# A change to a kernel

A Trainium2 kernel in raw Bass. Each change is traced through the code before it is run; then its result is given, and at the end why.

## The inputs

From the reference program:

~~~python
D_MODEL = 1024
BATCH = 1
SEQ = 256
DEPTH = 2
N_A = DEPTH // 2
N_B = DEPTH - N_A
H_A = 16
NOPE_A = 64
ROPE_A = 32
V_A = 64
Q_LORA = 768
KV_LORA = 256
WIDTH_A = H_A * V_A
QBLOCK = 128
H_B = 16
HD_B = 64
WIDTH_B = H_B * HD_B
MOBA_BLOCK = 256
MOBA_TOPK = 3
QCHUNK = 8
THETA = 10000.0
LN_EPS = 1e-5
RMS_EPS = 1e-6
ALPHA = (2 * DEPTH) ** 0.25
BETA = (8 * DEPTH) ** (-0.25)
DEPTH_2 = 1
EPS = 1e-6
GRID_W = 64
D_MIX = D_MODEL
GLA_HEADS = 4
GLA_DK = 64
GLA_DV = 128
GLA_KEY_WIDTH = GLA_HEADS * GLA_DK
GLA_WIDTH = GLA_HEADS * GLA_DV
GLA_GATE_RANK = 16
GLA_GATE_NORM = 16.0
GLA_CHUNK = 64
ATT_HEADS = 8
ATT_KV_HEADS = 2
ATT_HEAD_DIM = 64
ATT_WIDTH = ATT_HEADS * ATT_HEAD_DIM
ATT_KV_WIDTH = ATT_KV_HEADS * ATT_HEAD_DIM
Q_BLOCK = 128
ROPE_THETA = 10000.0
N_GROUPS = 8
EXPERTS_PER_GROUP = 8
N_EXPERTS = N_GROUPS * EXPERTS_PER_GROUP
TOP_K = 2
D_EXPERT = 512
MOE_BLOCK = 128
D_IN = 2336
_drawn_inputs = setup_inputs
def setup_inputs(seed=0):
    out = dict(first_inputs(seed))
    for name, value in second_inputs(seed + 1).items():
        if name != "x":
            out[name + "_2"] = value
    return out
def setup_inputs(seed=0):
    import zlib
    import numpy as np
    out = dict(_drawn_inputs(seed))
    spreads = {}
    factors = {'mla_q_norm': 8.0,
     'mla_kv_norm': 8.0,
     'gla_up_fwd_bias_2': 3.324,
     'gla_up_bwd_bias_2': 2.951,
     'gla_out_gain_2': 6.815,
     'q_norm_gain_2': 3.028,
     'k_norm_gain_2': 4.171,
     'att_out_gain_2': 3.177,
     'norm2_gain_2': 2.891,
     'b_group_2': 6.954,
     'b_expert_2': 8.0,
     'final_gain_2': 2.834}
    for name, (base, spread) in spreads.items():
        noise = np.random.default_rng([zlib.crc32(name.encode()), seed]).standard_normal(out[name].shape)
        drawn = base * np.exp(spread * noise) if base else spread * noise
        out[name] = __import__('jax').numpy.asarray(drawn.astype(out[name].dtype))
    for name, factor in factors.items():
        out[name] = (out[name] * factor).astype(out[name].dtype)
    return out
~~~

## The kernel

This version passes the check below. Parts that the changes do not touch are left out, as marked.

~~~python
from contextlib import ExitStack
import numpy as np
import concourse.bass as bass
from concourse import mybir
ALU = mybir.AluOpType
ACT = mybir.ActivationFunctionType
AX = mybir.AxisListType
F32 = mybir.dt.float32
F32R = mybir.dt.float32r
BF16 = mybir.dt.bfloat16
I32 = mybir.dt.int32
P = 128
D = 1024
SEQ = 256
TILES = SEQ // P
# ... lines 16 to 20 left out
HD = 64
# ... lines 22 to 30 left out
QH, KVH = 8, 2
NG, EPG = 8, 8
NE = NG * EPG
# ... lines 34 to 38 left out
BIG = 1e30
# ... lines 40 to 42 left out
SLOT = 4096
LAG = 2
BLOCKS = (
    [("mla_w_in", 8, a, n) for a, n in ((0, 512), (512, 512), (1024, 416), (1440, 320), (1760, 320))]
# ... lines 47 to 65 stand in the diff
        JOBS += [(_name, b, t) for b in range(_n) for t in range(TILES)]
JOB = {job: n for n, job in enumerate(JOBS)}
# ... lines 68 to 81 stand in the diff
GATE_TURNED_AT = {7: 0, 11: 1, 15: 2}
KV_ORDER = [(way, step) for step in range(SEQ // 64 - 1) for way in range(2)]
RSQRT = {}
_at = 0
for _n, (_name, _w) in enumerate((("mla", 4), ("ln0t0", 1), ("ln0t1", 1), ("ln1t0", 1), ("ln1t1", 1),
# ... lines 87 to 93 left out
def shape_constants():
# ... lines 95 to 106 left out
    row, col = np.floor(tok / 64).astype(f), (tok % 64).astype(f)
# ... lines 108 to 112 left out
    src, dst = i[:, None], i[None, :]
    same = (src // CHUNK) == (dst // CHUNK)
    fwd, bwd = same & (src <= dst), same & (src >= dst)
    mid_f, mid_b = same & (src % CHUNK <= CHUNK // 2 - 1), same & (src % CHUNK >= CHUNK // 2)
    out = {
        "ident": np.eye(P),
        "ones": np.ones((P, P)),
        "tri": src <= dst,
        "cum_fwd": np.concatenate([fwd.astype(f) - mid_f, fwd], 1),
# ... lines 122 to 128 stand in the diff
        "desc": np.tile(np.arange(NE, 0, -1), (P, 1)),
    }
    return {k: np.ascontiguousarray(v, dtype=f) for k, v in out.items()}
def const_layout():
    at, out = 0, {}
# ... lines 134 to 137 left out
def build(nc, t):
    where, const_cols = const_layout()
    with ExitStack() as ctx:
        def sb(name, shape, dt=F32):
            return ctx.enter_context(nc.sbuf_tensor(name, shape, dt))
        def sem(name):
            return ctx.enter_context(nc.semaphore(name))
        bank = [ctx.enter_context(nc.psum_tensor(f"bank{i}", [P, 512], F32)) for i in range(8)]
# ... lines 146 to 158 left out
        consts = sb("consts", [P, const_cols])
# ... lines 160 to 166 left out
        def within_spare(name, shape, at, dt=F32):
            return nc.alloc_sbuf_tensor_at(name, shape, dt, offset=spare_at + 4 * at)
        gate = within_spare("gate", [P, TILES, D], 0)
        probs = within_spare("probs", [P, 4, 256], 2048)
        probs_t = within_spare("probs_t", [P, 2, 256], 3072)
        att_kv = within_spare("att_kv", [P, TILES, 256], 3584)
        pair_probs = within_spare("pair_probs", [P, 2, 512], 2048)
        pair_probs_t = [within_spare(f"pair_probs_t{n}", [P, 512], at) for n, at in enumerate((3072, 3584, SLOT + 2752))]
        latent_row = within_spare("latent_row", [P, D], 3072)
# ... lines 176 to 181 stand in the diff
        val = sb("val", [P, TILES, D])
        stage_at = aligned()
        stage = sb("stage", [P, 4, 512])
        early_down = nc.alloc_sbuf_tensor_at("early_down", [P, SLOT], F32, offset=val_at)
# ... lines 186 to 198 left out
        small = sb("small", [P, 512])
# ... lines 200 to 211 left out
        def const(name):
            a, n = where[name]
            return consts[:, a:a + n]
        ident = const("ident")
# ... lines 216 to 286 left out
        block_landed = [sem(f"block_landed{i}") for i in range(FRONT)]
        proj_in_psum = sem("proj_in_psum")
# ... lines 289 to 294 stand in the diff
        rsqrt_done = sem("rsqrt_done")
        sumsq_done = sem("sumsq_done")
# ... lines 297 to 299 left out
        scores_in_psum = sem("scores_in_psum")
        max_done = sem("max_done")
        probs_done = sem("probs_done")
# ... lines 303 to 385 left out
        UNITS_A = UNITS_B = H * TILES
        UNITS_G = QH * TILES
        UNIT0 = {"a": 0, "b": UNITS_A, "g": UNITS_A + UNITS_B}
# ... lines 389 to 395 left out
        def pair_bank(p):
            if p < PAIRS // 2:
                return score_bank[p % 4]
            return (score_bank[0], score_bank[1], score_bank[3])[(p - PAIRS // 2) % 3]
# ... lines 400 to 450 left out
        def _(sp):
# ... lines 452 to 479 left out
            for b, (name, kc, first, n) in enumerate(BLOCKS):
# ... lines 481 to 486 left out
                dst = ring[:, slot_of(b), 0:kc * n].rearrange("p (c n) -> p c n", c=kc)
# ... lines 488 to 616 left out
        def _(pool):
# ... lines 618 to 650 left out
        def _(act):
            def split_first(i):
                w, _, hi = quarter_of(i)
# ... lines 654 to 670 left out
            def load_row(dst, src, signal):
                act.dma_start(dst, src.rearrange("(a n) -> a n", a=1).to_broadcast([P, src.shape[0]])).then_inc(
# ... lines 673 to 676 left out
            def start_job(job):
                act.wait_ge(proj_in_psum, JOB[job] + 1)
                return proj_bank[JOB[job] % 2]
# ... lines 680 to 687 left out
            def split_hi(b, piece, chunks=range(4)):
                k, w, _, hi = piece_of(b, piece)
# ... lines 690 to 703 left out
            def split_whole(b):
                for piece in range(2):
                    split_hi(b, piece)
            def drained(jobs, ahead=None):
                for job in jobs:
                    if ahead is not None:
                        pieces = (job[2],) if ahead == 1 else range(2) if job[2] == 0 else ()
                        for piece in pieces:
                            split_hi(split_ahead(block_of(job), ahead), piece)
                    yield job, start_job(job)
            split_whole(1)
            for job, src in drained([("mla_w_in", 0, tile) for tile in range(TILES)]):
# ... lines 716 to 719 left out
            for job, src in drained([("mla_w_in", 1, tile) for tile in range(TILES)], 1):
# ... lines 721 to 726 left out
            for (_, _, tile), src in drained([("mla_w_in", 2, tile) for tile in range(TILES)], 1):
# ... lines 728 to 744 left out
            for (_, _, tile), src in drained([("mla_w_in", 3, tile) for tile in range(TILES)], 1):
# ... lines 746 to 749 left out
            for (_, _, tile), src in drained([("mla_w_in", 4, tile) for tile in range(TILES)]):
# ... lines 751 to 775 left out
            neg_max = small[:, 336:336 + 80]
# ... lines 777 to 792 left out
            def softmax_pairs(kind):
                for p in range(PAIRS):
                    if kind == "b" and 12 <= p < 14:
                        for chunks in (range(2), range(2, 4)):
                            split_hi(block_of(("w_in_2", 0, 0)), p - 12, chunks)
                    keys = keys_of(heads_of(p)[1])
                    act.wait_ge(max_done, UNIT0[kind] + 2 * p + 2)
                    if p >= 2:
# ... lines 801 to 807 stand in the diff
                        mixed_to_hi(kind, p // 4 - 2)
                mixed_to_hi(kind, 2)
            def softmax_units():
                for u in range(UNITS_G):
                    head_squares(u)
                    n = UNIT0["g"] + u
                    act.wait_ge(max_done, n + 1)
                    if u >= 4:
                        act.wait_ge(tr_in_psum, TR["att_g"] + u - 4 + 1)
                    nc.scalar.activation(probs[:, u % 4, :], score_bank[u % 4][:, 0:SEQ], ACT.Exp,
                                         bias=neg_max[:, n:n + 1], accum_out=row_sum[:, n:n + 1]).then_inc(
# ... lines 819 to 836 left out
            def take_heads(job, index, scale=1.0):
                nc.scalar.mul(stage[:, index, :], start_job(job)[:], scale).then_inc(proj_in_sbuf, 1)
# ... lines 839 to 841 left out
            take_heads(("moba_w_kv", 0, 0), 0)
            stream_hi("x1", 1)
# ... lines 844 to 853 stand in the diff
                    split_whole(block_of(("moba_w_in", 2, 0)))
                src = start_job(("moba_w_in", b, tile))
                nc.scalar.mul(stage[:, n, :], src[:], SCALE_B).then_inc(proj_in_sbuf, 1)
# ... lines 857 to 870 stand in the diff
            act.wait_ge(out_in_psum, OUT0["b"] + 4)
            split_whole(block_of(("w_in_2", 1, 0)))
# ... lines 873 to 876 left out
            def norm1(tile):
                n, a, _ = RSQRT[f"norm1t{tile}"]
# ... lines 879 to 891 left out
            act.wait_ge(proj_in_sbuf, JOB["moba_w_o", 1, 1] + 1)
# ... lines 893 to 900 left out
            for tile in range(TILES):
# ... lines 902 to 905 left out
                nc.scalar.activation(log, log, ACT.Ln, bias=const("ones")[:, 0:1]).then_inc(decay_log, 1)
# ... lines 907 to 911 left out
            for tile in range(TILES):
                at = slice(tile * P, tile * P + P)
                for way in range(2):
# ... lines 915 to 920 left out
                    nc.scalar.activation(k_out[:, tile, way, :], out_bank[n % 2][:, 0:GW], ACT.Exp,
                                         scale=1 / 16).then_inc(cum_exp, 1)
# ... lines 923 to 928 left out
            for tile in range(TILES):
                src = start_job(("w_in_2", 4, tile))
                nc.scalar.activation(gate[:, tile, 0:512], src[:], ACT.Silu, scale=norm1(tile)).then_inc(
# ... lines 932 to 939 left out
            for tile in range(TILES):
                act.wait_ge(proj_in_sbuf, JOB["w_out_2", 1, tile] + 1)
                squares(res[:, tile, :], 186 + tile, unused).then_inc(sumsq_done, 1)
                n, a, _ = RSQRT[f"norm2t{tile}"]
# ... lines 944 to 990 left out
            n, a, _ = RSQRT["finalt1"]
# ... lines 992 to 994 left out
        def _(dve):
# ... lines 996 to 1010 left out
            def drain(dst, gain=None, rows=P, width=512):
# ... lines 1012 to 1032 left out
            def split_lo(b, pieces=(0, 1), chunks=range(4)):
                for piece in pieces:
                    k, w, lo, hi = piece_of(b, piece)
                    dve.wait_ge(hi_ready, k + 1)
                    n = BLOCKS[b][3]
                    if BLOCKS[b][0] != "w_in_2":
                        if len(chunks) < 4:
                            at = slice(n * chunks[0], n * (chunks[-1] + 1))
                            w, lo, hi = w[:, at], lo[:, at], hi[:, at]
                        last = nc.vector.tensor_tensor(lo, w, hi.bitcast(F32), ALU.subtract)
                    else:
                        for c in chunks:
                            gain = gain_cols[:, GAIN_N1 + 4 * piece + c:GAIN_N1 + 4 * piece + c + 1]
                            at = slice(n * c, n * c + n)
                            last = nc.vector.scalar_tensor_tensor(lo[:, at], w[:, at], gain, hi[:, at].bitcast(F32),
                                                                  ALU.mult, ALU.subtract)
                    if chunks[-1] == 3:
                        last.then_inc(split_ready, 1)
# ... lines 1051 to 1078 left out
            split_lo(1)
            nc.vector.memset(stage.rearrange("p n (h d) -> p n h d", h=4)[:, :, :, QKD:P], 0.0)
            dve.wait_ge(tr_in_psum, TR["gains"] + 1)
# ... lines 1082 to 1087 stand in the diff
                pairs = g.rearrange("p (d two) -> p d two", two=2)
                scale = HD ** -0.5 if k == 0 else 1.0
                for tile in range(TILES):
                    at = slice(HD * tile, HD * tile + HD)
                    cos, sin = const("cos_g")[:, at], const("sin_g")[:, at].rearrange("p (d two) -> p d two", two=2)
                    nc.vector.scalar_tensor_tensor(rope_g[:, 2 * k, at], cos, scale, g, ALU.mult, ALU.mult)
                    for x in range(2):
                        dst = rope_g[:, 2 * k + 1, at].rearrange("p (d two) -> p d two", two=2)[:, :, x]
# ... lines 1096 to 1158 left out
            def heads_out(dst, n, per, rows):
                b, tile = n // TILES, n % TILES
                drain(dst[0:rows, per * b:per * b + per, tile * P:tile * P + P], rows=rows, width=per * P)
            for n in range(8 + LAG):
# ... lines 1163 to 1166 left out
                if n - LAG >= 4:
                    i = n - LAG - 4
                    nc.vector.tensor_copy(
                        stage[:, i, :].rearrange("p (h d) -> p h d", h=4)[:, :, NOPE:QKD],
                        key_rope[:, i % 2:i % 2 + 1, :].to_broadcast([P, 4, ROPE])).then_inc(key_rope_placed, 1)
# ... lines 1172 to 1186 left out
            neg_max = small[:, 336:336 + 80]
# ... lines 1188 to 1200 left out
                nc.vector.tensor_tensor(xt_lo[mixed_at(k)], mixed_half(k), xt_hi[mixed_at(k)].bitcast(F32),
                                        ALU.subtract).then_inc(mixed_split, 1)
# ... lines 1203 to 1213 stand in the diff
            def attention_pairs(kind, beside=()):
                for step in range(PAIRS + 2):
                    if step < PAIRS:
                        pair_max(kind, step)
                    if step == PAIRS + 1:
                        link(invert(kind, 3))
                        g, inv = gate_half(kind, 3)
                        nc.vector.tensor_tensor(g, g, inv, ALU.mult).then_inc(mixed_ready, 1)
                    if step >= 2:
                        pair_turned(step - 2)
                    if step in GATE_TURNED_AT:
                        gate_turned(GATE_TURNED_AT[step])
                    if step - 1 in GATE_TURNED_AT:
                        gate_multiplied(kind, GATE_TURNED_AT[step - 1])
                    if step - 2 in GATE_TURNED_AT:
                        mixed_to_lo(kind, GATE_TURNED_AT[step - 2])
                    if step in (5, 9, 13):
                        invert(kind, step // 4 - 1).then_inc(inverse_ready, 1)
                    if step in beside:
                        beside[step]()
            def attention(units, depth, beside):
                for u in range(units + depth + 1):
                    if u < units:
                        n = UNIT0["g"] + u
                        dve.wait_ge(scores_in_psum, n + 1)
                        nc.vector.tensor_reduce(neg_max[:, n:n + 1], score_bank[u % 4][:, 0:SEQ],
                                                AX.X, ALU.max, negate=True).then_inc(max_done, 1)
# ... lines 1241 to 1246 left out
                    if m >= 0 and m % 8 == 7:
# ... lines 1248 to 1250 left out
                        dve.wait_ge(probs_done, UNIT0["g"] + m + 1)
                        link(nc.vector.reciprocal(inv, sums))
                        dve.wait_ge(out_in_psum, OUT0["g"] + k + 1)
                        nc.vector.tensor_tensor(
                            wide[:, k, 512:1024].rearrange("p (h d) -> p h d", h=8),
                            out_bank[k % 2][:].rearrange("p (h d) -> p h d", h=8),
                            inv.rearrange("p (h a) -> p h a", a=1).to_broadcast([P, 8, HD]), ALU.mult).then_inc(
# ... lines 1258 to 1268 left out
            def add_half(name, tile, b):
                n, half = JOB[name, b, tile], slice(512 * b, 512 * b + 512)
                dve.wait_ge(proj_in_psum, n + 1)
                nc.vector.scalar_tensor_tensor(res[:, tile, half], res[:, tile, half], ALPHA, proj_bank[n % 2][:],
                                               ALU.mult, ALU.add).then_inc(proj_in_sbuf, 1)
                dve.wait_ge(proj_in_sbuf, n + 1)
                return nc.vector.bn_stats(stats[:, b, :], res[:, tile, half])
            def layer_norm(layer, tile):
# ... lines 1277 to 1284 left out
                nc.vector.scalar_tensor_tensor(res[:, tile, :], res[:, tile, :], r, ln_row[:, 1, :], ALU.mult,
                                               ALU.add).then_inc(res_ready, 1)
# ... lines 1287 to 1306 left out
            def rope_b(x, tile, heads, cos, sin, swap, n):
# ... lines 1308 to 1330 left out
                return nc.vector.tensor_tensor(x, c, s, ALU.add)
            def rope_heads(name, roped, b, tile):
                dve.wait_ge(proj_in_sbuf, JOB[name, b, tile] + 1)
                rope_b(stage[:, 2 * b + tile, :], tile, 8, const("cos_b")[:, HD * tile:HD * tile + HD],
                       const("sin_b")[:, HD * tile:HD * tile + HD], "halves", 0).then_inc(heads_roped, 1)
                dve.wait_ge(heads_roped, roped)
            rope_heads("moba_w_kv", 9, 0, 0)
# ... lines 1338 to 1349 stand in the diff
                pairs = q_b[:, 8 * b:8 * b + 8, tile * P:tile * P + P].rearrange("p (c two) s -> p c two s", two=2)
                for odd in range(2):
                    rows = slice(HD * odd, HD * odd + HD)
                    last = nc.vector.tensor_copy(pairs[rows, :, odd, :],
# ... lines 1354 to 1372 stand in the diff
            attention_pairs("b", {
                10: lambda: split_lo(block_of(("moba_w_o", 1, 0)), (1,), range(0, 2)),
                11: lambda: split_lo(block_of(("moba_w_o", 1, 0)), (1,), range(2, 4)),
                14: lambda: split_lo(first_att, (0,)), 15: lambda: split_lo(first_att, (1,))})
            nc.vector.memset(up_w, 0.0).then_inc(up_zeroed, 1)
            output_side(1, "moba_w_o", lambda: None, block_of(("w_in_2", 1, 0)))
# ... lines 1379 to 1435 left out
            for n, (way, step) in enumerate(KV_ORDER):
                chunk = step if way == 0 else NCHUNK - 1 - step
                src = sum_bank[n % 4][:].rearrange("p (a e) -> p a e", a=2)
                dst = state_of(way, step)
                dve.wait_ge(kv_in_psum, n + 1)
                if step == 0:
                    nc.vector.tensor_copy(dst, src).then_inc(state_ready, 1)
# ... lines 1443 to 1450 left out
            for tile in range(TILES):
                for way in range(2):
                    mask = const("cum_fwd" if way == 0 else "cum_bwd")[:, P:2 * P].bitcast(I32)
                    for odd in range(2):
# ... lines 1455 to 1457 left out
                        dst = masked[:, way, :].rearrange("p (a o s) -> p a o s", a=2, o=2)[:, :, odd, :]
# ... lines 1459 to 1486 left out
            def add_output(tile, half):
# ... lines 1488 to 1490 left out
                nc.vector.tensor_tensor(res[:, tile, at], res[:, tile, at], proj_bank[n % 2][:], ALU.add).then_inc(
# ... lines 1492 to 1649 left out
            with dve.If(most > SLOTS):
                dve.wait_ge(final_in_psum, TILES)
                with dve.Fori(1, PASSES) as p:
                    dve.wait_ge(onehot_ready, 3 * ROUNDS * p)
                    nc.vector.tensor_scalar(rank[:], rank[:], -float(SLOTS), None, ALU.add).then_inc(rank_moved, 1)
# ... lines 1655 to 1686 left out
        def _(pe):
# ... lines 1688 to 1700 left out
            def project(job, between=()):
# ... lines 1702 to 1704 left out
                _, kc, _, width = BLOCKS[b]
# ... lines 1706 to 1717 left out
            def project_piece(job, piece, chunks=range(4)):
                n = JOB[job]
                tile, b = job[2], block_of(job)
                k, _, lo, hi = piece_of(b, piece)
                per = BLOCKS[b][1] // 2
                lo, hi = (a.rearrange("p (c n) -> p c n", c=per) for a in (lo, hi))
                dst = proj_bank[n % 2][:, 0:BLOCKS[b][3]]
# ... lines 1725 to 1736 left out
            def project_keys(part, tile):
                n = JOB["mla_w_ukv", part, tile]
                k, _, lo, hi = piece_of(block_of(("mla_w_ukv", 0, 0)), part // 2)
# ... lines 1740 to 1752 left out
            def project_split(name, b):
                for piece in range(2):
                    for tile in range(TILES):
                        project_piece((name, b, tile), piece)
            def xt_ready():
                pe.wait_ge(tr_in_sbuf, tr[0])
            def attention_pairs(kind, scores, values, last_job, beside):
                def score(p):
                    h, tile = heads_of(p)
                    keys, dst = keys_of(tile), pair_bank(p)
                    before = pair_before(p)
                    if before is not None:
                        pe.wait_ge(probs_done, UNIT0[kind] + 2 * before + 2)
                    if p == 2:
# ... lines 1767 to 1775 stand in the diff
                    pe.wait_ge(tr_in_sbuf, tr_of_pair(kind, p) + 1)
                    if p % 4 == 0 and p >= 8:
                        pe.wait_ge(out_drained, OUT0[kind] + p // 4 - 1)
                    for k in range(keys // P):
                        for j in range(2):
                            at = slice(keys * j + P * k, keys * j + P * k + P)
                            last = nc.tensor.matmul(
                                out_bank[p // 4 % 2][HD * j:HD * j + HD, P * (p % 4):P * (p % 4) + P],
                                values(h + j, k), pair_probs_t[p % 3][:, at], start=(k == 0),
                                stop=(k == keys // P - 1))
                    if p % 4 == 3:
                        last.then_inc(out_in_psum, 1)
                for step in range(PAIRS + 3):
                    if step < PAIRS:
                        score(step)
                    p = step - 2
                    if 0 <= p < PAIRS:
                        pe.wait_ge(probs_done, UNIT0[kind] + 2 * p + 2)
                        transposes([pair_probs[:, p % 2, P * k:P * k + P]
                                    for k in range(2 * keys_of(heads_of(p)[1]) // P)])
                    if step in GATE_TURNED_AT:
                        gate_transposed(kind, GATE_TURNED_AT[step])
                    for task in beside.get(step, ()):
                        task()
                    for p in (step - 4, step - 3) if step >= 4 and step % 2 == 0 else ():
                        multiply_values(p)
# ... lines 1802 to 1804 left out
            def attention(units, depth, scores, values, beside):
                def score(u):
                    dst = score_bank[u % 4]
                    if u >= 4:
                        pe.wait_ge(probs_done, UNIT0["g"] + u - 3)
                    lhs, rhs = scores(u % QH, u // QH)
                    nc.tensor.matmul(dst[:, 0:SEQ], lhs, rhs, start=True, stop=True).then_inc(scores_in_psum, 1)
                for u in range(units + depth + 1):
# ... lines 1813 to 1819 left out
                    if 0 <= m < units:
                        pe.wait_ge(probs_done, UNIT0["g"] + m + 1)
# ... lines 1822 to 1844 left out
            def first_quarter(i):
                _, lo, hi = (a.rearrange("p (c n) -> p c n", c=2) for a in quarter_of(i))
# ... lines 1847 to 1898 left out
            for n in range(8 + LAG):
                if n < 8:
                    project_keys(n // TILES, n % TILES)
                if n < LAG:
# ... lines 1903 to 1908 stand in the diff
                return q_a[:, h, tile * P:tile * P + P], k_a[:, h, 0:keys]
            def values_ab(h, k):
# ... lines 1911 to 1913 left out
            def bank_read(kind, p):
                return lambda: pe.wait_ge(probs_done, UNIT0[kind] + 2 * p + 2)
            def first_output(kind, name):
                def part(b, piece, chunk):
                    return lambda: project_piece((name, b, 0), piece, (chunk,))
                return {10: (mixed_to_come(kind, 0), bank_read(kind, 6), part(0, 0, 0)),
                        11: (part(0, 0, 1),), 12: (part(0, 0, 2),), 13: (part(0, 0, 3),),
                        14: (mixed_to_come(kind, 1), part(0, 1, 0), part(0, 1, 1)),
                        15: (part(0, 1, 2), part(0, 1, 3)),
                        16: (bank_read(kind, 13), part(1, 0, 0), part(1, 0, 1)),
                        17: (part(1, 0, 2),), 18: (part(1, 0, 3),)}
# ... lines 1925 to 1947 left out
            attention_pairs("a", scores_a, values_ab, ("mla_w_ukv", 3, 1), first_output("a", "mla_w_o"))
            rest_of_output("a", "mla_w_o", "moba_w_kv", 0)
            def heads_back(n, roped):
                pe.wait_ge(heads_roped, roped)
                transposes(staged_heads(n, P))
# ... lines 1953 to 1970 stand in the diff
                transposes([z_in[:, tile, :]])
# ... lines 1972 to 2115 left out
            def pick_first(tile):
                pe.wait_ge(onehot_ready, tile + 1)
                pe.wait_ge(routed_ready, tile + 1)
                for c in range(KD):
                    last = nc.tensor.matmul(bank[c // 4][:, P * (c % 4):P * (c % 4) + P], routed[:, tile, c, :],
                                            onehot[:, tile, :], start=(tile == 0 and c % 4 == 0), stop=(tile == TILES - 1),
                                            skip_group_check=True)
# ... lines 2123 to 2131 left out
            nc.tensor.matmul(ranks_in[1], const("ones"), chosen[:, 0, :], start=True, stop=False, skip_group_check=True)
# ... lines 2133 to 2138 left out
            nc.tensor.matmul(ranks_in[1], const("tri"), chosen[:, 1, :], start=False, stop=True,
                             skip_group_check=True).then_inc(ranks_in_psum, 1)
            for tile in range(TILES):
                last = nc.tensor.matmul(counts_in, const("ones"), chosen[:, tile, :], start=(tile == 0),
                                        stop=(tile == 1))
# ... lines 2144 to 2221 left out
            def expert_round(n, fixed=None, unsignalled=0):
# ... lines 2223 to 2230 left out
                for k in range(4):
                    tile, half = k // 2, k % 2
                    nc.tensor.matmul(final_sum[tile][half][:], back[:, P * tile:P * tile + P],
                                     expert_out[:, 512 * half:512 * half + 512], start=False, stop=False,
                                     skip_group_check=True).then_inc(sum_in_psum, 1)
            def last_round(n):
# ... lines 2237 to 2254 left out
                def packed_sums(e):
                    pe.wait_ge(last_back_ready, 1)
                    down_drained(GROUP * n + e + 3)
                    for turn in range(2):
                        pe.wait_ge(final_begun, 2 * e + turn + 1)
                        for tile, j in ((0, turn), (0, 2 + turn), (1, 1 - turn), (1, 3 - turn)):
                            rows = slice(SLOTS * j, SLOTS * j + SLOTS)
                            last = nc.tensor.matmul(final_sum[tile][j // 2][:, 256 * (j % 2):256 * (j % 2) + 256],
                                                    last_back[rows, P * (2 * e + tile):P * (2 * e + tile) + P],
                                                    last_out[e][rows, :], start=False, stop=(e == 1 and turn == 1),
                                                    skip_group_check=True)
# ... lines 2266 to 2303 left out
~~~

## The check

Each version is built for the chip and then run in the instruction-level simulator with its race detector on. The run must end, and the outputs must be finite and agree with the reference within bounds. A version can fail by a data race, a semaphore race, a deadlock, NaN or inf, wrong values, a read of memory that it has not written, or a refusal by the build. The simulator fills memory that was never written with NaN and refuses most reads of bytes that still belong to an earlier tile. The race detector takes semaphore waits and drains, with what follows from them, as order. Queue order serves between TensorE's matmuls and transposes, except in the row-tile case below; on another engine it does not order a compute instruction's write after an earlier compute instruction's read, whatever the distance. It also counts as data races, when nothing orders them, two engines on one PSUM bank and 32-partition quadrant, reads included; two matmuls from different row tiles of one tiling mode into one bank and quadrant; and two Pool instructions in which different Q7 cores both read or both write the same 16 partitions, the cores being counted from each operand's start partition. A wait on an engine's compute instruction covers its earlier compute instructions. Most reads of SBUF or PSUM bytes last written under another tensor's name are refused, padding included.

## Change 1, to the kernel above

~~~diff
--- before.py
+++ after.py
@@ -47,19 +47,22 @@
     + [("mla_w_uq", 6, 384 * b, 384) for b in range(4)]
     + [("mla_w_ukv", 2, 0, 2048)]
     + [("mla_w_o", 8, 512 * b, 512) for b in range(2)]
-    + [("moba_w_kv", 8, 512 * b, 512) for b in range(4)]
+    + [("moba_w_kv", 8, 512 * b, 512) for b in range(3)]
     + [("moba_w_in", 8, 512 * b, 512) for b in range(4)]
+    + [("moba_w_kv", 8, 512 * 3, 512)]
     + [("moba_w_o", 8, 512 * b, 512) for b in range(2)]
     + [("w_in_2", 8, a, n) for a, n in ((1536, 416), (1952, 384), (0, 512), (512, 512), (1024, 512))]
     + [("w_out_2", 8, 512 * b, 512) for b in range(2)]
 )
 JOBS = []
 for _name, _n, _tile_outer in (("mla_w_in", 5, 0), ("mla_w_uq", 4, 0), ("mla_w_ukv", 4, 0), ("mla_w_o", 2, 1),
-                               ("moba_w_kv", 4, 0), ("moba_w_in", 4, 0), ("moba_w_o", 2, 1),
+                               ("moba_w_kv", 3, 0), ("moba_w_in", 4, 0), ("moba_w_v", 1, 0), ("moba_w_o", 2, 1),
                                ("w_in_2", 5, 0), ("w_out_2", 2, 1)):
     if _name in ("moba_w_kv", "w_in_2"):
         JOBS += [(_name, b, t) for t in range(TILES) for b in range(2)]
         JOBS += [(_name, b, t) for b in range(2, _n) for t in range(TILES)]
+    elif _name == "moba_w_v":
+        JOBS += [("moba_w_kv", 3, t) for t in range(TILES)]
     elif _tile_outer:
         JOBS += [(_name, b, t) for t in range(TILES) for b in range(_n)]
     else:
@@ -68,14 +71,17 @@
 def block_of(job):
     name, b, _ = job
     first = min(i for i, x in enumerate(BLOCKS) if x[0] == name)
+    if (name, b) == ("moba_w_kv", 3):
+        return first + 7
     return first if name == "mla_w_ukv" else first + b
 LAST_JOB = [max(n for n, job in enumerate(JOBS) if block_of(job) == b) for b in range(len(BLOCKS))]
 SPLIT = [n for n, block in enumerate(BLOCKS) if block[0] != "w_out_2"]
 HI_AREA = dict(zip(SPLIT, ("ring5", "ring1", "heads", "ring5", "ring1",
                            "query", "ring5", "ring1", "rest", "latents",
                            "ring5", "ring1",
-                           "heads", "values", "ring5", "ring1",
-                           "heads", "ring5", "ring1", "ring5",
+                           "heads", "values", "ring5",
+                           "heads", "ring1", "ring5", "ring1",
+                           "ring5",
                            "stage", "ring1",
                            "ring5", "values", "ring1", "ring5", "ring1")))
 PAIRS = H
@@ -122,7 +128,6 @@
         "cum_bwd": np.concatenate([bwd.astype(f) - mid_b, bwd], 1),
         "rest_fwd": same & (src > dst),
         "rest_bwd": same & (src < dst),
-        "open": np.zeros((P, P)),
         "causal": np.where(dst > src, -BIG, 0.0),
         "cos_a": cos_a, "sin_a": sin_a, "cos_b": cos_b, "sin_b": sin_b, "cos_g": cos_g, "sin_g": sin_g,
         "iota": np.tile(np.arange(1, SLOTS + 1), (P, 1)),
@@ -176,6 +181,8 @@
         xt_lo = within_spare("xt_lo", [P, KD, SEQ], SLOT, F32R)
         rope_g = within_spare("rope_g", [P, 4, 128], SLOT + 2048)
         z_in = within_spare("z_in", [P, TILES, 32], SLOT + 2560)
+        ident_b = within_spare("ident_b", [P, P], SLOT + 2624, BF16)
+        causal_b = within_spare("causal_b", [P, P], SLOT + 2688, BF16)
         wide_at = aligned()
         wide = sb("wide", [P, TILES, D])
         val_at = aligned()
@@ -289,6 +296,7 @@
         proj_in_sbuf = sem("proj_in_sbuf")
         tr_in_psum = sem("tr_in_psum")
         tr_in_sbuf = sem("tr_in_sbuf")
+        masks_cast = sem("masks_cast")
         q_b_zeroed = sem("q_b_zeroed")
         power_set = sem("power_set")
         rsqrt_asked = sem("rsqrt_asked")
@@ -801,7 +809,7 @@
                         act.wait_ge(tr_in_psum, tr_of_pair(kind, p - 2) + 1)
                     for j in range(2):
                         n, at = UNIT0[kind] + 2 * p + j, slice(keys * j, keys * j + keys)
-                        nc.scalar.activation(pair_probs[:, p % 2, at], pair_bank(p)[:, at], ACT.Exp, scale=-1.0,
+                        nc.scalar.activation(pair_probs[:, p % 2, at], pair_bank(p)[:, at], ACT.Exp,
                                              bias=neg_max[:, n:n + 1], accum_out=row_sum[:, n:n + 1]).then_inc(
                             probs_done, 1)
                     if p in (8, 12):
@@ -844,10 +852,14 @@
             take_heads(("moba_w_kv", 1, 0), 2)
             split_whole(block_of(("moba_w_kv", 2, 0)))
             take_heads(("moba_w_kv", 0, 1), 1)
-            split_whole(block_of(("moba_w_kv", 3, 0)))
+            split_whole(block_of(("moba_w_in", 0, 0)))
             take_heads(("moba_w_kv", 1, 1), 3)
-            for (_, b, tile), src in drained([("moba_w_kv", b, tile) for b in (2, 3) for tile in range(TILES)], 2):
+            def take_values(b, tile):
+                src = start_job(("moba_w_kv", b, tile))
                 nc.scalar.copy(val[:, tile, 512 * (b - 2):512 * (b - 1)], src[:]).then_inc(proj_in_sbuf, 1)
+            split_whole(block_of(("moba_w_in", 1, 0)))
+            for tile in range(TILES):
+                take_values(2, tile)
             act.wait_ge(tr_in_psum, TR["k_b"] + 4)
             for n, (b, tile) in enumerate([(b, tile) for b in range(2) for tile in range(TILES)]):
                 if n == 0:
@@ -857,14 +869,18 @@
             for b, tile in [(b, tile) for b in (2, 3) for tile in range(TILES)]:
                 if (b, tile) == (2, 0):
                     split_whole(block_of(("moba_w_in", 3, 0)))
-                if (b, tile) == (2, 1):
+                if (b, tile) == (3, 0):
+                    split_whole(block_of(("moba_w_kv", 3, 0)))
+                if (b, tile) == (3, 1):
                     act.wait_ge(tr_in_psum, TR["q_b"] + 4)
                     split_whole(block_of(("moba_w_o", 0, 0)))
-                if (b, tile) == (3, 0):
-                    split_whole(block_of(("moba_w_o", 1, 0)))
                 src = start_job(("moba_w_in", b, tile))
                 nc.scalar.activation(gate[:, tile, 512 * (b - 2):512 * (b - 1)], src[:], ACT.Silu).then_inc(
                     proj_in_sbuf, 1)
+            nc.scalar.activation(small[:, 194:195], const("ones")[:, 0:1], ACT.Exp)
+            split_whole(block_of(("moba_w_o", 1, 0)))
+            for tile in range(TILES):
+                take_values(3, tile)
             softmax_pairs("b")
             load_ln(1)
             mixed_to_hi("b", 3)
@@ -1082,6 +1098,8 @@
             nc.vector.tensor_copy(gain_cols[:], tr_bank[0][:, 0:GAIN_ROWS]).then_inc(tr_in_sbuf, 1)
             tr[0] += 1
             dve.wait_ge(consts_landed, 16)
+            nc.vector.tensor_copy(ident_b[:], ident)
+            nc.vector.tensor_copy(causal_b[:], const("causal")).then_inc(masks_cast, 1)
             dve.wait_ge(small_landed, 80)
             for k in range(2):
                 g = head_gain[:, HD * k:HD * k + HD]
@@ -1203,11 +1221,9 @@
             def pair_max(kind, p):
                 n, keys = UNIT0[kind] + 2 * p, keys_of(heads_of(p)[1])
                 dve.wait_ge(scores_in_psum, n + 2)
-                end = where["causal"][0] + P
-                for j in range(2):
-                    scores = pair_bank(p)[:, keys * j:keys * j + keys]
-                    nc.vector.tensor_tensor_reduce(scores, scores, consts[:, end - keys:end], -1.0, BIG, ALU.add, ALU.min,
-                                                   neg_max[:, n + j:n + j + 1]).then_inc(max_done, 1)
+                nc.vector.tensor_reduce(neg_max[:, n:n + 2],
+                                        pair_bank(p)[:, 0:2 * keys].rearrange("p (h k) -> p h k", h=2),
+                                        AX.X, ALU.max, negate=True).then_inc(max_done, 2)
             def pair_turned(p):
                 width = 2 * keys_of(heads_of(p)[1])
                 drain(pair_probs_t[p % 3][:, 0:width].rearrange("p (c s) -> p c s", s=P), width=width)
@@ -1338,12 +1354,12 @@
             rope_heads("moba_w_kv", 10, 1, 0)
             split_lo(block_of(("moba_w_kv", 2, 0)))
             rope_heads("moba_w_kv", 11, 0, 1)
-            split_lo(block_of(("moba_w_kv", 3, 0)))
+            split_lo(block_of(("moba_w_in", 0, 0)))
             rope_heads("moba_w_kv", 12, 1, 1)
-            split_lo(block_of(("moba_w_in", 0, 0)))
+            split_lo(block_of(("moba_w_in", 1, 0)))
             for n in (0, 2, 1, 3):
                 heads_out(k_b, n, 4, P)
-            split_lo(block_of(("moba_w_in", 1, 0)))
+            split_lo(block_of(("moba_w_in", 2, 0)))
             def queries_out(n):
                 b, tile = n // TILES, n % TILES
                 dve.wait_ge(tr_in_psum, tr[0] + 1)
@@ -1354,19 +1370,18 @@
                                                  tr_bank[tr[0] % 2][rows, :].rearrange("p (c s) -> p c s", s=P))
                 last.then_inc(tr_in_sbuf, 1)
                 tr[0] += 1
-            split_lo(block_of(("moba_w_in", 2, 0)))
             for n in range(4):
                 rope_heads("moba_w_in", 13 + n, n // TILES, n % TILES)
                 if n == 1:
                     queries_out(0)
                     queries_out(1)
+            split_lo(block_of(("moba_w_in", 3, 0)))
             dve.wait_ge(router_landed, 32)
             nc.vector.tensor_tensor(router_w[:], router_w[:], gain_cols[:, GAIN_N2:GAIN_N2 + KD].rearrange(
                 "p (c a) -> p c a", a=1).to_broadcast([P, KD, NG + NE]), ALU.mult).then_inc(router_scaled, 1)
-            split_lo(block_of(("moba_w_in", 3, 0)), (0,))
             for n in (2, 3):
                 queries_out(n)
-            split_lo(block_of(("moba_w_in", 3, 0)), (1,))
+            split_lo(block_of(("moba_w_kv", 3, 0)))
             split_lo(block_of(("moba_w_o", 0, 0)))
             split_lo(block_of(("moba_w_o", 1, 0)), (0,))
             first_att = block_of(("w_in_2", 0, 0))
@@ -1767,9 +1782,11 @@
                         pe.wait_ge(proj_in_sbuf, JOB[last_job] + 1)
                     for j in range(2):
                         lhs, rhs = scores(h + j, tile, keys)
-                        last = nc.tensor.matmul(dst[:, keys * j:keys * j + keys], lhs, rhs, start=(j == 0), stop=(j == 1),
-                                                skip_group_check=True)
-                    last.then_inc(scores_in_psum, 2)
+                        nc.tensor.matmul(dst[:, keys * j:keys * j + keys], lhs, rhs, start=(j == 0), stop=False,
+                                         skip_group_check=True)
+                    nc.tensor.matmul(dst[:, 0:2 * keys].rearrange("p (h k) -> p h k", h=2)[:, :, keys - P:keys],
+                                     ident_b[:], causal_b.rearrange("p (a k) -> p a k", a=1).to_broadcast([P, 2, P]),
+                                     start=False, stop=True, skip_group_check=True).then_inc(scores_in_psum, 2)
                 def multiply_values(p):
                     h, tile = heads_of(p)
                     keys = keys_of(tile)
@@ -1903,6 +1920,7 @@
                     query_heads(8 - LAG + n)
                 else:
                     key_heads(n - LAG)
+            pe.wait_ge(masks_cast, 1)
             def scores_a(h, tile, keys):
                 if tile == 0 and h % 4 == 0:
                     pe.wait_ge(tr_in_sbuf, TR["k_a"] + h // 2 + 2)
@@ -1953,18 +1971,18 @@
             project_split("moba_w_kv", 2)
             for i, n in enumerate((0, 2, 1, 3)):
                 heads_back(n, 9 + i)
-            project_split("moba_w_kv", 3)
             for b in range(4):
                 for piece in range(2):
                     for tile in range(TILES):
                         project_piece(("moba_w_in", b, tile), piece)
                     for n in (2 * b - 2, 2 * b - 1) if b in (1, 2) and piece == 0 else ():
                         heads_back(n, 13 + n)
+            project_split("moba_w_kv", 3)
             xt_ready()
             def scores_b(h, tile, keys):
                 return q_b[:, h, tile * P:tile * P + P], k_b[:, h // 2, 0:keys]
             pe.wait_ge(q_b_zeroed, 2)
-            attention_pairs("b", scores_b, values_ab, ("moba_w_in", 3, 1), first_output("b", "moba_w_o"))
+            attention_pairs("b", scores_b, values_ab, ("moba_w_kv", 3, 1), first_output("b", "moba_w_o"))
             rest_of_output("b", "moba_w_o", "w_in_2", 1)
             for tile in range(TILES):
                 pe.wait_ge(proj_in_sbuf, JOB["w_in_2", 0, tile] + 1)
~~~

### Trace

Step 1. The hunks, in order.
- BLOCKS and JOBS: the fourth `moba_w_kv` block and its two jobs move behind `moba_w_in`. `block_of` returns `first + 7` for it, and HI_AREA is re-dealt.
- Constants: `"open"` is dropped. `ident_b` and `causal_b` (bf16) enter the spare area, with a semaphore `masks_cast`.
- ACT: Exp loses `scale=-1.0`. The splits and value copies are reordered. An Exp into `small[:, 194:195]` is added.
- DVE: two casts are added, `pair_max` becomes one `tensor_reduce` over the pair, and the `split_lo` calls are reordered.
- PE: a bf16 mask matmul is added per pair, plus a wait on `masks_cast`. `project_split("moba_w_kv", 3)` moves, and `last_job` becomes `("moba_w_kv", 3, 1)`.

Step 2. Block numbers. mla_w_in is 0-4, uq 5-8, ukv 9, mla_w_o 10-11, kv0-2 are 12-14, in0-3 are 15-18, kv3 is 19, moba_w_o is 20-21, w_in_2 is 22-26 and w_out_2 is 27-28. For kv3, `first + 7` = 12 + 7 = 19, which matches. SPLIT has 27 entries. The new areas are 12 heads, 13 values, 14 ring5, 15 heads, 16 ring1, 17 ring5, 18 ring1, 19 ring5, 20 stage, 21 ring1, and then the old five for 22-26. The total is still 27. The job order is kv0/kv1 by tile, kv2, in0-3, kv3, o. PE issues project_split(kv,2), the in loop, project_split(kv,3) and then the output, so `JOB % 2` banks follow issue order.

Step 3. Does ACT produce hi pieces in block order? DVE waits `hi_ready, k + 1`. ACT splits 14, 15, 16, then at n == 0 17, at (2,0) 18, at (3,0) 19, at (3,1) 20, after the loop 21, and at p = 12 and 13 block 22. The order ascends. DVE's split_lo order is 14, 15, 16, 17, 18, 19, 20, 21 piece 0, 21 piece 1 at steps 10 and 11, 22. This also ascends.

Step 4. Is a hi area overwritten while PE reads it?
- in0 into heads (last kv0): the split comes after `take_heads(("moba_w_kv", 0, 1), 1)`, which waited for kv0's last job.
- in1 into ring1: the last owner, block 11, is long finished.
- in2 into ring5 (last kv2): it follows `take_values(2, tile)` for both tiles.
- in3 into ring1 (last in1): it follows all four stage copies, the last of which waits for in1 tile 1.
- kv3 into ring5 (last in2): it sits at (3,0), after start_job of in2 tile 1.
- o0 into stage: it follows `act.wait_ge(tr_in_psum, TR["q_b"] + 4)`, so the four query transposes have read stage.
- o1 into ring1 (last in3): it follows start_job of (3,1). Block 22 into ring5 (last kv3) follows `take_values(3, tile)`.

Every reuse has an ACT wait on the old reader. The inner waits of split_hi are left out and are not needed for this.

Step 5. Can the new order lock? PE runs kv2, then heads_back with `9 + i`. DVE's rope 12 follows split_lo(in0), whose hi ACT makes before take_heads(1,1). DVE then needs in1's hi, which ACT makes directly afterwards without waiting on DVE output beyond that. ACT next drains kv2 and waits for k_b's four transposes. DVE empties those in heads_out before it asks for in2's hi, so there is no cycle. PE needs in0 and in1 lo, both already issued. `queries_out(0)` and `(1)` wait for transposes placed after in1 piece 0, which need in0 drained and heads_roped 13 and 14. ACT drains in0 after in2's split, and DVE raises 13 and 14 before queries_out. For the tail, DVE's split_lo(in3) needs ACT (2,0), which comes after in1 is drained. PE's heads_back(2), (3) need 15 and 16, raised before that. split_lo(kv3) needs ACT (3,0), behind in2, which PE finishes without DVE's later work. PE's kv3 banks need in3 drained, which ACT does before splitting o1. No block index is split earlier in the stream than the same index was before, so loads are not asked for sooner.

Step 6. Are the moved values complete before reading? `take_values(3, tile)` writes val columns 512:1024. PE waits `proj_in_sbuf, JOB[last_job] + 1` at p == 2, and last_job is now kv3 tile 1, the final job of the phase. multiply_values first runs at step 4, after that wait. The xt_hi operand for kv3 is rewritten only from p = 8 by mixed_to_hi, which follows take_values on ACT.

Step 7. Spare bytes. In 4-byte columns past SLOT: xt_lo is 0-2048, rope_g 2048-2560, z_in 2560-2624, ident_b 64 columns 2624-2688, causal_b 2688-2752, and pair_probs_t[2] starts at 2752. The two fit the gap exactly. Whether an unprinted tensor, or the hi area "rest", covers the gap is in left-out lines. The printed tensors do not.

Step 8. Cast order. DVE waits `consts_landed, 16` before both copies. The inc is on the second copy, and a wait on it covers the first. PE waits `masks_cast, 1` before attention "a", and "b" comes later on the same queue. The printed lines show no later write of these bytes.

Step 9. Mask matmul. The stationary operand is ident_b [128,128] and the moving one is causal_b broadcast to [128,2,128], both bf16, 256 columns. The output is `[:, :, keys - P:keys]`. For keys = 128 this is columns 0-127 and 128-255; for keys = 256 it is 128-255 and 384-511, within one bank of 512 fp32. identity.T @ causal gives row = query, column = key, so it is the same mask. -1e30 lies in bf16's range. Bits: j = 0 has start=True, j = 1 finds clear bits and overwrites, and the mask with start=False adds where bits are set, as the Trainium skill's PSUM page states. Are there different row tiles? Operands of "b" and the mask both start at partition 0. For "a", the rows are presumed also to start at 0, so there is no shift to another row tile. Columns that never see stop=True do no harm on the chip, because last_mm has no effect.

Step 10. The sign of softmax. Before, the scores were stored negated and Exp used scale -1. Now they stay positive, `negate=True` gives -max, and Exp(score - max) is right. Masked entries give 0, and the diagonal keeps each maximum finite. The reduce reads [128,2,keys] and writes two columns. max_done rises by 2, and ACT waits for 2p+2, so totals before "g" are unchanged. The bank is read by DVE after `scores_in_psum`, by ACT after max_done, and rewritten by PE after probs_done. Dropping DVE's in-place write removes no wait.

Step 11. "open" was read only through `end - keys`, now gone from the printed code. The Exp into small column 194 reads ones, and ACT has by then passed waits on DVE work issued behind consts_landed. Who else uses column 194 is left out. Squares use 186 and 187, and neg_max starts at 336.

Step 12. Weighing. No printed line gives a fault. The riskiest new access is PE's read of ident_b and causal_b through both attentions. `pe.wait_ge(masks_cast, 1)` closes its order and the 2624-2752 gap its space. What remains is in unprinted users of that gap and of column 194. The forecast is that the version passes.

Verdict before the run: it passes the check (chance of passing: 80 in 100).

### Result

The version passed the check. It also gave the right result on a Trainium2 chip.

## Why change 1 passed

A near version failed with a data race:

~~~text
PsumBankConflict: PSUM bank conflict (core 0): Activation READ(bank4) and the earlier DVE WRITE(bank4) both use PSUM bank 4, partitions 0-31, and nothing orders them: the earlier instruction is DVE instruction #125 and engine Activation is only synchronized with DVE instructions through #124.
[cut]
~~~

From that version to this one (the hunks that bear on the fault; 17 others are left out):

~~~diff
--- before.py
+++ after.py
@@ -797,10 +805,10 @@
                             split_hi(block_of(("w_in_2", 0, 0)), p - 12, chunks)
                     keys = keys_of(heads_of(p)[1])
+                    act.wait_ge(max_done, UNIT0[kind] + 2 * p + 2)
                     if p >= 2:
                         act.wait_ge(tr_in_psum, tr_of_pair(kind, p - 2) + 1)
                     for j in range(2):
                         n, at = UNIT0[kind] + 2 * p + j, slice(keys * j, keys * j + keys)
-                        act.wait_ge(max_done, n + 1)
-                        nc.scalar.activation(pair_probs[:, p % 2, at], pair_bank(p)[:, at], ACT.Exp, scale=-1.0,
+                        nc.scalar.activation(pair_probs[:, p % 2, at], pair_bank(p)[:, at], ACT.Exp,
                                              bias=neg_max[:, n:n + 1], accum_out=row_sum[:, n:n + 1]).then_inc(
                             probs_done, 1)
@@ -1204,9 +1222,7 @@
                 n, keys = UNIT0[kind] + 2 * p, keys_of(heads_of(p)[1])
                 dve.wait_ge(scores_in_psum, n + 2)
-                end = where["causal"][0] + P
-                for j in range(2):
-                    scores = pair_bank(p)[:, keys * j:keys * j + keys]
-                    nc.vector.tensor_tensor_reduce(scores, scores, consts[:, end - keys:end], -1.0, BIG, ALU.add, ALU.min,
-                                                   neg_max[:, n + j:n + j + 1]).then_inc(max_done, 1)
+                nc.vector.tensor_reduce(neg_max[:, n:n + 2],
+                                        pair_bank(p)[:, 0:2 * keys].rearrange("p (h k) -> p h k", h=2),
+                                        AX.X, ALU.max, negate=True).then_inc(max_done, 2)
             def pair_turned(p):
                 width = 2 * keys_of(heads_of(p)[1])
~~~

The riskiest spot is a pair's PSUM bank. PE writes both halves of it, DVE reduces it and ACT exponentiates it. The deciding rule comes from the check and the message, and the PSUM page agrees: two engines on one bank and quadrant need an order, even when they touch different columns.

In the near version DVE ran one `tensor_tensor_reduce(scores, scores, ...)` per half, each writing back into the bank and raising `max_done` by 1. ACT waited `max_done, n + 1` inside the half loop. ACT's first Exp could therefore read the bank while DVE wrote the second half. The message fits: ACT knows DVE only through #124 while DVE #125 writes bank 4. That #124 and #125 are the two halves of one pair is likely, since the message does not name them.

Here a single `tensor_reduce` reads both halves and signals `.then_inc(max_done, 2)`. ACT waits `UNIT0[kind] + 2 * p + 2` before either Exp, so DVE has finished with the bank. The passing kernel still had the two in-place writes, and that same whole-pair wait protected it.

The mask now enters on PE. The added matmul carries the `scores_in_psum` increment of 2, so DVE starts after it. `pe.wait_ge(masks_cast, 1)` orders its operands after the casts. Its start=False adds onto columns whose bits the score matmuls set.

The trace in hindsight. The forecast was right. Step 10 decided it: it walked the bank from `scores_in_psum` to `max_done` to `probs_done` and noted the whole-pair wait of 2p+2, which the near version lacked. Step 7 rested on left-out lines for other users of columns 2624 to 2752, step 10's follow-on (step 11) for column 194, and step 9 presumed the start row of the "a" operands. The pass settles these for the simulator's check, and the chip run gave the right result too. The trace ranked the casts as the riskiest access and gave the bank hand-over less weight.

To carry over. When two engines share a PSUM bank and quadrant in halves, check that the consumer waits for the producer's last access to the whole bank, not just to the half it is about to read, or that the producer's later access waits for the consumer.
